# A change to a kernel

A Trainium2 kernel in Tile for eight cores. Each change is traced through the code before it is run; then its result is given, and at the end why.

## The inputs

From the reference program:

~~~python
D_MODEL = 2048
BATCH = 1
SEQ = 256
DEPTH = 2
N_MIXERS = 2
N_LAYERS_A = (DEPTH + 1) // 2
N_LAYERS_B = DEPTH // 2
CHUNK = 128
SGU_WIDTH = D_MODEL
SGU_GROUP = 128
SGU_HEADS = SGU_WIDTH // SGU_GROUP
SSM_WIDTH = D_MODEL
SSM_GROUP = 16
SSM_HEADS = SSM_WIDTH // SSM_GROUP
SSM_STATE = 64
DT_MIN = 1e-3
DT_MAX = 1e-1
FFN_HIDDEN = 5632
CONV_WIDTH = 3
EPS = 1e-6
kernel_name = 'hybrid_sgu_s5_convffn'
_first_inputs = setup_float32
~~~

The reference program's inputs, by name, type and shape, before any split over the cores:

~~~text
x: bfloat16 [1, 256, 2048]
norm_mix_g: bfloat16 [2, 2048]
norm_ffn_g: bfloat16 [2, 2048]
a_w_in: bfloat16 [1, 2048, 4096]
a_g_v: bfloat16 [1, 2048]
a_w_s: bfloat16 [1, 16, 128, 128]
a_b_s: bfloat16 [1, 16, 128]
a_w_out: bfloat16 [1, 2048, 2048]
b_w_in: bfloat16 [1, 2048, 2048]
b_a_re: bfloat16 [1, 128, 64]
b_a_im: bfloat16 [1, 128, 64]
b_log_dt: bfloat16 [1, 128]
b_b_re: bfloat16 [1, 128, 64, 16]
b_b_im: bfloat16 [1, 128, 64, 16]
b_c_re: bfloat16 [1, 128, 16, 64]
b_c_im: bfloat16 [1, 128, 16, 64]
b_d: bfloat16 [1, 2048]
b_w_glu: bfloat16 [1, 2048, 4096]
f_w_up: bfloat16 [2, 2048, 11264]
f_conv_w: bfloat16 [2, 3, 11264]
f_conv_b: bfloat16 [2, 11264]
f_w_down: bfloat16 [2, 5632, 2048]
final_g: bfloat16 [2048]
~~~

## The kernel

This version passes the check below. Parts that the changes do not touch are left out, as marked.

~~~python
import math
from concourse import mybir
import concourse.bass as bass
from concourse.masks import make_identity
BF = mybir.dt.bfloat16
F16 = mybir.dt.float16
F32 = mybir.dt.float32
I32 = mybir.dt.int32
ALU = mybir.AluOpType
ACTF = mybir.ActivationFunctionType
AX = mybir.AxisListType
ET = mybir.EngineType
G8 = [list(range(8))]
EPS = 1e-6
ALLAX = ("core_a", "core_b", "hbm")
HID = 704
FH = 5632
SQD = math.sqrt(2048.0)
TINY = 1e-30
US_TOP = 32768.0
def input_shard_spec():
    return {
# ... lines 23 to 37 left out
def kernel(tc, ins, outs):
    nc = tc.nc
    out = outs[0]
    V, S, P, T = nc.vector, nc.scalar, nc.gpsimd, nc.tensor
# ... lines 42 to 46 left out
    ):
        def psm(shape, dt=F32, name="pm"):
            return pm.tile(shape, dt, name=name, tag="pm")
        def psd(shape, dt=F32, name="pd"):
            return pd.tile(shape, dt, name=name, tag="pd")
        def const(shape, dt, name):
            return cp.tile(shape, dt, name=name)
        def work(shape, dt, name, tag=None, bufs=2):
            return kp.tile(shape, dt, name=name, tag=tag or name, bufs=bufs)
        pid = nc.sync.partition_id()
        bufN = [const([128, 8, 2, 130], F16, f"bufN{h}") for h in range(4)]
        bufH = [[const([128, 8, 2, 128], BF, f"bufH{h}{s}") for s in range(3)] for h in range(2)]
        NST = 12
        gst = [const([128, 8, 1], F32, f"gst{i}") for i in range(NST)]
        shared = [*bufN, *bufH[0], *bufH[1], *gst]
        plain = lambda b: b[:].rearrange("p r m t -> p (r m t)")[:, 0:2048]
        as_rmt = lambda a: a.rearrange("p (r m t) -> p r m t", r=8, m=2)
        usb = [as_rmt(plain(bufN[2 + h])) for h in range(2)]
        gyb = [as_rmt(plain(bufN[h]).bitcast(BF)) for h in range(2)]
        bufF = [plain(bufN[h]).bitcast(BF).rearrange("p (r f) -> p r f", r=8) for h in range(2)]
        idb = const([128, 128], BF, "idb")
        make_identity(nc, idb[:])
# ... lines 69 to 71 left out
        V.tensor_copy(idh[:], idb[:])
        onf = const([128, 128], F32, "onf")
        V.memset(onf[:], 1.0)
        gmd = const([128, 1], F32, "gmd")
        mhalf = const([128, 1], F32, "mhalf")
# ... lines 77 to 81 left out
        P.memset(nmsg[0][:, :, 0:2], 0.0)
        hres = const([128, 2, 2, 128], F32, "hres")
        htok = const([128, 2, 256], F32, "htok")
        wA = const([128, 16, 768], BF, "wA")
        up0 = const([128, 16, 512], BF, "up0")
        upg = const([128, 16, 448], BF, "upg")
        upv = const([128, 16, 448], BF, "upv")
        dn = const([128, 8, 6, 256], BF, "dn")
        def carver(flat):
            at = [0]
            def carve(shape, dt):
                n = math.prod(shape) * (2 if dt in (F32, I32) else 1)
                a = flat[:, at[0]:at[0] + n]
                at[0] += n
                assert at[0] <= flat.shape[1], at
                if dt != BF:
                    a = a.bitcast(dt)
                if len(shape) == 1:
                    return a
                names = "abcde"[:len(shape)]
                return a.rearrange(f"p ({' '.join(names)}) -> p {' '.join(names)}", **dict(zip(names, shape)))
            return carve
        in_upv = carver(upv[:].rearrange("p k c -> p (k c)"))
        in_dn = carver(dn[:].rearrange("p r i c -> p (r i c)"))
        pend = []
        def wload(dst, src, depth=4):
            i = nc.sync.dma_start(dst, src)
            if len(pend) >= depth:
                tc.add_manual_dep(i.ins, pend[-depth].ins.name, mybir.DependencyInfo(mybir.DependencyClass.Sync, mybir.DependencyReason.DATA), reason="paced weights")
            pend.append(i)
        kpc = lambda a: a.rearrange("(k p) c -> p k c", p=128)
        def load_up(l, depth, part=slice(0, 4)):
            wu = ins["f_w_up"]
            for dst, c0, n in ((up0[:, :, 0:256], 0, 256), (up0[:, :, 256:512], FH, 256), (upg, 256, 448), (upv, FH + 256, 448))[part]:
                for k0 in range(0, 16, 4):
                    wload(dst[:, k0:k0 + 4, :], kpc(wu[l, 128 * k0:128 * k0 + 512, bass.ds(pid * HID + c0, n)]), depth)
        def load_dn(l, depth):
            wd = ins["f_w_down"][l].rearrange("(r q) c -> q r c", r=8)
            for i in range(6):
                n = 128 if i < 5 else 64
                wload(dn[0:n, :, i, :], wd[128 * i:128 * i + n], depth)
        xin = ins["x"]
        xr = [in_upv([2048], BF) for h in range(2)]
        for h in range(2):
            nc.sync.dma_start(xr[h], xin[0, 128 * h:128 * h + 128, :])
        w_in = ins["a_w_in"]
        for c0, s0 in ((256, 2048), (0, 0)):
            for k0 in range(0, 16, 8):
                wload(wA[:, k0:k0 + 8, c0:c0 + 256], kpc(w_in[0, 128 * k0:128 * k0 + 1024, bass.ds(pid * 256 + s0, 256)]), 8)
        wload(wA[:, :, 512:768], kpc(ins["a_w_out"][0]), 8)
        gr4 = const([64, 128], BF, "gr4")
        for i, nm in enumerate(("norm_mix_g", "norm_ffn_g")):
            S.dma_start(gr4[32 * i:32 * i + 32, :], ins[nm][:].rearrange("l (k p) -> (l k) p", p=128))
        wsr = const([128, 2, 128], BF, "wsr")
        S.dma_start(wsr[:], ins["a_w_s"][0].rearrange("h t s -> t h s"))
        gvb = const([128, 256], BF, "gvb")
        S.dma_start(gvb[:], ins["a_g_v"][0, :].partition_broadcast(128))
        gr = const([8, 128], BF, "gr")
        bsr = const([2, 128], BF, "bsr")
        S.dma_start(bsr[:], ins["a_b_s"][0])
        a3 = const([8, 2, 128], BF, "a3")
        ldt = const([8, 2], BF, "ldt")
        P.dma_start(a3[:, 0, :], ins["b_a_re"][0].rearrange("(q e) p -> q (e p)", e=2))
        P.dma_start(a3[:, 1, :], ins["b_a_im"][0].rearrange("(q e) p -> q (e p)", e=2))
        P.dma_start(ldt[:], ins["b_log_dt"][0].rearrange("(q e) -> q e", e=2))
        P.dma_start(gr[6:8, :], ins["b_d"][0, :].rearrange("(k p) -> k p", p=128))
        xsh = in_upv([2, 256], BF)
        braw = in_dn([2, 8, 16], BF)
        craw = in_dn([2, 2, 64], BF)
        cwr = const([16, 768], BF, "cwr")
        fcw, fcb = ins["f_conv_w"], ins["f_conv_b"]
        def late_loads():
            for ri, nm in enumerate(("re", "im")):
                P.dma_start(braw[:, ri], ins["b_b_" + nm][0].rearrange("(q e) p c -> (e p) q c", e=2))
                P.dma_start(craw[:, ri], ins["b_c_" + nm][0].rearrange("(t g) c p -> (g c) t p", t=2))
            pidp = nc.gpsimd.partition_id()
            P.dma_start(xsh, xin[0, :, bass.ds(pidp * 256, 256)].rearrange("(h p) c -> p h c", p=128))
            for i, (nm, l) in enumerate((("norm_ffn_g", 0), ("norm_mix_g", 1), ("norm_ffn_g", 1))):
                P.dma_start(gr[2 * i:2 * i + 2, :], ins[nm][l, bass.ds(pidp * 256, 256)].rearrange("(k p) -> k p", p=128))
            P.dma_start(cwr[0:12, 0:704], fcw[:].rearrange("l v (g c) -> (l v g) c", g=2)[:, bass.ds(pidp * HID, 704)])
            P.dma_start(cwr[12:16, 0:704], fcb[:].rearrange("l (g c) -> (l g) c", g=2)[:, bass.ds(pidp * HID, 704)])
        load_up(0, 3, slice(0, 3))
        with (
            tc.collective(replica_groups=G8, shared_outs=[b[:] for b in shared], sems=48) as cc,
            tc.manual_schedule(engines={ET.PE, ET.DVE, ET.Activation, ET.Pool}),
        ):
            nsem = [0]
            def allgather(dst, src, pat):
                sem = cc.sems[nsem[0]]
                nsem[0] += 1
                inc = cc.remote_dma_broadcast_einops(dst, src, remote_sem=sem, repeat=pat)
                cc.wait_inc(sem, inc, acquire=[dst])
            nst = [0]
            def gather_stat(st):
                g = gst[nst[0] % NST]
                nst[0] += 1
                allgather(g[:], st, "R p f -> S p R f")
                return g[:].rearrange("p r f -> p (r f)")
            def rsq(src, name, add_eps=True):
                if add_eps:
                    e = work([128, 1], F32, "rsqe")
                    V.tensor_scalar(e[:], src, 2048 * EPS, None, op0=ALU.add)
                    src = e[:]
                r = work([128, 1], F32, name)
                P.tensor_tensor(r[:], src, mhalf[:], op=ALU.pow)
                return r
            def bcast_cols(r, scale, pool=psd):
                dg = work([128, 128], F32, "dg", tag="m5", bufs=6)
                V.tensor_scalar(dg[:], idf[:], r, scale, op0=ALU.mult, op1=ALU.mult)
                ps = pool([128, 128], name="rb")
                T.matmul(ps[:], onf[:], dg[:], start=True, stop=True)
                return ps
            ga64 = const([64, 1], F32, "ga64")
            V.tensor_reduce(ga64[:], gr4[:], op=ALU.max, axis=AX.X, apply_absolute_value=True)
            ps = psm([1, 64])
            T.transpose(ps[:], ga64[:], idf[0:64, 0:64])
            ps16 = psm([128, 16], BF)
            T.transpose(ps16[:], gr4[0:16, :], idb[0:16, 0:16])
            g16 = const([128, 16], F32, "g16")
# ... lines 201 to 203 left out
            V.tensor_scalar(gm1[:], gm1[:], TINY, None, op0=ALU.max)
            ps = psm([128, 4])
            T.matmul(ps[:], onf[0:1, :], gm1[:], start=True, stop=True)
            gmx = const([128, 8], F32, "gmx")
            V.tensor_copy(gmx[:, 0:4].rearrange("p (l n) -> p n l", l=2), ps[:].rearrange("p (n l) -> p n l", n=2))
            V.reciprocal(gmx[:, 4:8], gmx[:, 0:4])
            S.activation(gmd[:], onf[:, 0:1], ACTF.Exp)
            xT, xsc = [], []
            for h in range(2):
                ss = work([128, 2], F32, "xss")
                j1 = plain(bufH[0][1])
                S.activation(j1[:, 0:1024], xr[h][:, 0:1024], ACTF.Square, accum_out=ss[:, 0:1])
                j2 = plain(bufH[0][2])
                V.scalar_tensor_tensor(j2[:, 0:1024], xr[h][:, 1024:2048], 1.0, xr[h][:, 1024:2048], op0=ALU.mult, op1=ALU.mult, accum_out=ss[:, 1:2])
                s1 = work([128, 1], F32, "xs1")
                V.scalar_tensor_tensor(s1[:], ss[:, 0:1], 2048 * EPS, ss[:, 1:2], op0=ALU.add, op1=ALU.add)
                r = rsq(s1[:], "xrr", False)
                rg = work([128, 1], F32, "xrg")
                V.tensor_scalar(rg[:], r[:], gmx[:, 4:5], SQD, op0=ALU.mult, op1=ALU.mult)
                xsc.append(rg)
            xns = [[in_dn([512], F16) for _ in range(4)] for _ in range(2)]
            def x_norm(h):
                for q in range(4):
                    S.activation(xns[h][q], xr[h][:, 512 * q:512 * q + 512], ACTF.Copy, scale=xsc[h][:])
            def x_turn(h):
                t = plain(bufH[h][0]).bitcast(F16).rearrange("p (k t) -> p k t", k=16)
                for q in range(4):
                    ps = psd([128, 4, 128], F16)
                    for i in range(4):
                        T.transpose(ps[:, i, :], xns[h][q][:, 128 * i:128 * i + 128], idh[:])
                    V.tensor_tensor(t[:, 4 * q:4 * q + 4, :], ps[:], g16[:, 4 * q:4 * q + 4].unsqueeze(2).to_broadcast([128, 4, 128]), op=ALU.mult)
                xT.append(t)
            def warm(n):
                ps = psm([128, 4, 128], name="warm")
                for _ in range(n):
                    T.matmul(ps[:], idb[:], idb[:].unsqueeze(1).to_broadcast([128, 4, 128]), start=True, stop=True)
            s5 = {}
            def s5_prep():
# ... lines 242 to 256 left out
                NM = 9 + 33
# ... lines 258 to 262 left out
                MAGIC = 12582912.0
                def frac(dst, src, tmp):
                    V.tensor_scalar(tmp, src, MAGIC, None, op0=ALU.add)
                    V.tensor_scalar(tmp, tmp, -MAGIC, None, op0=ALU.add)
                    V.tensor_tensor(dst, src, tmp, op=ALU.subtract)
# ... lines 268 to 388 left out
            prep = s5_prep()
            def step(n=1):
                for _ in range(n):
                    next(prep, None)
            def step_to(label):
                while next(prep, label) != label:
                    pass
            vt, vst, ut, ust = [], [], [], []
            def v_part(h):
                psv = psm([128, 256], name="psv")
                for k in range(16):
                    T.matmul(psv[:], xT[h][:, k, :], wA[:, k, 256:512], start=k == 0, stop=k == 15)
                v = in_dn([256], F32)
                S.activation(v[:], psv[:], ACTF.Gelu_apprx_tanh, scale=gmx[:, 0:1])
                st = work([128, 1], F32, "vst")
                vj = work([128, 256], F32, "vj", tag="t1k", bufs=5)
                S.activation(vj[:], v[:], ACTF.Square, accum_out=st[:])
                vst.append(gather_stat(st[:]))
                vt.append(v)
            def u_part(h):
                psu = psm([128, 256], name="psu")
                for k in range(16):
                    T.matmul(psu[:], xT[h][:, k, :], wA[:, k, 0:256], start=k == 0, stop=k == 15)
                u = in_dn([256], F32)
                S.activation(u[:], psu[:], ACTF.Gelu_apprx_tanh, scale=gmx[:, 0:1])
                ut.append(u)
                um = work([128, 1], F32, "um")
                V.tensor_reduce(um[:], u[:], op=ALU.max, axis=AX.X, apply_absolute_value=True)
                V.tensor_scalar(um[:], um[:], sbd[:], TINY, op0=ALU.mult, op1=ALU.max)
                ust.append(gather_stat(um[:]))
            finv = {}
            def spatial(h):
                rv = rsq(reduce1(nc, work, vst[h], ALU.add, "vs1"), "rv")
                vr = work([128, 256], F16, "vr", tag="m5", bufs=6)
                V.tensor_scalar(vr[:], vt[h][:], rv[:], SQD, op0=ALU.mult, op1=ALU.mult)
                bd = reduce1(nc, work, ust[h], ALU.max, "bd")
                f = work([128, 1], F32, "f")
                V.reciprocal(f[:], bd)
                V.tensor_scalar(ut[h][:], ut[h][:], f[:], US_TOP, op0=ALU.mult, op1=ALU.mult)
                ps = psm([128, 256], name="pss")
                for i in range(2):
                    T.matmul(ps[:, 128 * i:128 * i + 128], wsT[:, i, :], vr[:, 128 * i:128 * i + 128], start=True, stop=True)
                sg = work([128, 256], F32, "sg", tag="t1k", bufs=5)
                V.tensor_tensor(sg[:], ps[:], gvb[:], op=ALU.mult)
                us = work([128, 256], F16, "us", tag="m5", bufs=6)
                for i in range(2):
                    sl = slice(128 * i, 128 * i + 128)
                    V.scalar_tensor_tensor(us[:, sl], sg[:, sl], bsT[:, i:i + 1], ut[h][:, sl], op0=ALU.add, op1=ALU.mult)
                ps = psm([128, 2, 128], F16, name="pst")
                for i in range(2):
                    T.transpose(ps[:, i, :], us[:, 128 * i:128 * i + 128], idh[:])
                um = work([128, 2, 128], F16, "usm", tag="m5", bufs=6)
                S.copy(um[:], ps[:])
                allgather(usb[h], um[:], "R p m t -> S p R m t")
                ps = bcast_cols(bd, 1.0 / US_TOP)
                fi = in_dn([128], F32)
                S.copy(fi[:], ps[:])
                finv[h] = fi
            warm(16)
            late_loads()
            x_norm(0)
# ... lines 450 to 452 left out
            step_to("mag")
            ps = psm([128, 2], BF)
            T.transpose(ps[:], bsr[:], idb[0:2, 0:2])
            bsT = const([128, 2], F32, "bsT")
# ... lines 457 to 459 left out
            wl1 = const([128, 2], F32, "wl1")
            V.tensor_reduce(wl1[:], wsr[:], op=ALU.add, axis=AX.X, apply_absolute_value=True)
            V.scalar_tensor_tensor(wl1[:], wl1[:], 46.0, gvm[:], op0=ALU.mult, op1=ALU.mult)
            bab = const([128, 2], F32, "bab")
            V.tensor_reduce(bab[:], bsT[:].unsqueeze(2), op=ALU.max, axis=AX.X, apply_absolute_value=True)
            V.tensor_tensor(wl1[:], wl1[:], bab[:], op=ALU.add)
            sbd = const([128, 1], F32, "sbd")
            V.tensor_reduce(sbd[:], wl1[:], op=ALU.max, axis=AX.X)
# ... lines 468 to 473 left out
            wsT = const([128, 2, 128], BF, "wsT")
            ps = psm([128, 2, 128], BF)
            for i in range(2):
                T.transpose(ps[:, i, :], wsr[:, i, :], idb[:])
            V.tensor_copy(wsT[:], ps[:])
            P.affine_select(out=wsT[:], in_=wsT[:], pattern=[[0, 2], [1, 128]], compare_op=ALU.is_ge, fill=0.0, base=0, channel_multiplier=-1)
            for h in range(2):
                ps = psm([128, 2, 128], BF)
                for m in range(2):
                    T.transpose(ps[:, m, :], xsh[:, h, 128 * m:128 * m + 128], idb[:])
                V.tensor_copy(hres[:, h], ps[:])
            step_to("q")
            step_to("bb")
            u_part(1)
            load_up(0, 3, slice(3, 4))
            ps = psm([128, 8], BF)
            T.transpose(ps[:], gr[:], idb[0:8, 0:8])
            gT = const([128, 8], F32, "gT")
            V.tensor_copy(gT[:], ps[:])
            for i in range(3):
                V.tensor_scalar(gT[:, 2 * i:2 * i + 2], gT[:, 2 * i:2 * i + 2], gmx[:, 5 + i:6 + i], None, op0=ALU.mult)
            V.tensor_copy(cwr[:, 704:768], cwr[:, 640:704])
            ps = psm([128, 6, 16], BF)
            for i in range(6):
                T.transpose(ps[:, i, :], cwr[:, 128 * i:128 * i + 128], idb[0:16, 0:16])
            cw = const([128, 6, 2, 2, 4], F32, "cw")
            for l in range(2):
# ... lines 501 to 503 left out
            for l in range(2):
                V.tensor_scalar(cw[:, :, l, :, 0:3], cw[:, :, l, :, 0:3], gmx[:, 2 * l + 1:2 * l + 2], None, op0=ALU.mult)
            cmx = const([128, 2, 4], F32, "cmx")
            for g in range(2):
                V.tensor_copy(cmx[64 * g:64 * g + 64], cw[64 * g:64 * g + 64, 5, :, g, :])
            step_to("ce")
            step(2)
            warm(4)
            spatial(0)
            warm(4)
            step(1)
            spatial(1)
            warm(6)
            step(3)
            stt, ghs = {}, {}
            def pub_stat(h, gi):
                sq = work([128, 2, 128], F32, "sq", tag="t1k", bufs=5)
                S.activation(sq[:], hres[:, h], ACTF.Square)
                ps = psd([128, 1], name="pst")
                for m in range(2):
                    T.matmul(ps[:], sq[:, m, :], onf[:, 0:1], start=m == 0, stop=m == 1)
                st = work([128, 1], F32, "hst")
                V.tensor_scalar(st[:], ps[:], 256 * EPS, None, op0=ALU.add)
                stt[h] = gather_stat(st[:])
                gh = work([128, 2, 128], F32, "gh")
                for m in range(2):
                    S.activation(gh[:, m, :], hres[:, h, m, :], ACTF.Copy, scale=gT[:, 2 * gi + m:2 * gi + m + 1])
                ghs[h] = gh
            def pub_msg(h, dst):
                r = rsq(reduce1(nc, work, stt[h], ALU.add, "hs1"), "hr", False)
                rb = bcast_cols(r[:], SQD)
                if h == 1:
                    V.tensor_copy(nmsg[1][:, :, 0:2], nmsg[0][:, :, 128:130])
                V.tensor_tensor(nmsg[h][:, :, 2:130], ghs[h][:], rb[:].unsqueeze(1).to_broadcast([128, 2, 128]), op=ALU.mult)
                allgather(dst[:], nmsg[h][:], "R p m t -> S p R m t")
            flat = lambda b: b[:].rearrange("p r m t -> p (r m) t")
            def a_out(h):
                ps = psm([128, 2, 128])
                w = usb[h].rearrange("p r m t -> p (r m) t")
                for m in range(2):
                    for k in range(16):
                        T.matmul(ps[:, m, :], wA[:, k, 512 + 128 * m:640 + 128 * m], w[:, k, :], start=k == 0, stop=k == 15)
                tmp = work([128, 2, 128], F32, "tmp", tag="t1k", bufs=5)
                V.tensor_tensor(tmp[:], ps[:], finv[h].unsqueeze(1).to_broadcast([128, 2, 128]), op=ALU.mult)
                V.tensor_tensor(hres[:, h], hres[:, h], tmp[:], op=ALU.add)
            unfinished = []
            def up_flush():
                while unfinished:
                    unfinished.pop()()
            def up_pair(l, h, i):
                hn = flat(bufN[h])
                if i < 5:
                    if i < 2:
                        wg, wv = up0[:, :, 128 * i:128 * i + 128], up0[:, :, 256 + 128 * i:384 + 128 * i]
                    else:
                        wg, wv = upg[:, :, 128 * i - 256:128 * i - 128], upv[:, :, 128 * i - 256:128 * i - 128]
                    ps = psm([128, 2, 130], name="pup")
                    for a, w in enumerate((wg, wv)):
                        for k in range(16):
                            T.matmul(ps[:, a, :], w[:, k, :], hn[:, k, :], start=k == 0, stop=k == 15)
                    zs = [(ps[:, a, :], cw[:, i, l, a, :]) for a in range(2)]
                else:
                    ps = psm([128, 130], name="pup")
                    for k in range(16):
                        T.matmul(ps[0:64, :], upg[:, k, 384:448], hn[:, k, :], start=k == 0, stop=k == 15)
                        T.matmul(ps[64:128, :], upv[:, k, 384:448], hn[:, k, :], start=k == 0, stop=k == 15)
                    zs = [(ps[:], cmx[:, l, :])]
                accs = [work([128, 128], F32, "acc", bufs=6) for _ in zs]
                for acc, (z, c) in zip(accs, zs):
                    S.activation(acc[:], z[:, 2:130], ACTF.Identity, scale=c[:, 2:3], bias=c[:, 3:4])
                for k in (1, 0):
                    for acc, (z, c) in zip(accs, zs):
                        V.scalar_tensor_tensor(acc[:], z[:, k:k + 128], c[:, k:k + 1], acc[:], op0=ALU.mult, op1=ALU.add)
                th = work([128, 128], F32, "th", bufs=3)
                n = 128 if i < 5 else 64
                gate, tv = accs[0][0:n, :], th[0:n, :]
                S.activation(tv, gate, ACTF.Tanh, scale=0.5)
                up_flush()
                def finish():
                    if i < 5:
                        val = accs[1][:]
                    else:
                        vl = work([64, 128], F32, "vl")
                        V.tensor_copy(vl[:], accs[0][64:128, :])
                        val = vl[:]
                    V.scalar_tensor_tensor(tv, tv, 1.0, gate, op0=ALU.add, op1=ALU.mult)
                    V.tensor_tensor(hm[h][i // 2][0:n, i % 2, :], tv, val, op=ALU.mult)
                    if i % 2:
                        allgather(bufH[h][i // 2][:], hm[h][i // 2][:], "R p m t -> S p R m t")
                unfinished.append(finish)
                if i == 5:
                    up_flush()
            def ffn_down_T(h):
                pss = [psd([128, 128], name=f"pd{m}") for m in range(2)]
                for s in range(3):
                    for m in range(2):
                        for r in range(8):
                            for i in range(2):
                                T.matmul(pss[m][:], dn[:, r, 2 * s + i, 128 * m:128 * m + 128], bufH[h][s][:, r, i, :],
                                         start=s == 0 and r == 0 and i == 0, stop=s == 2 and r == 7 and i == 1)
                for m in range(2):
                    V.tensor_tensor(hres[:, h, m, :], hres[:, h, m, :], pss[m][:], op=ALU.add)
            def ffn_down_tok(h):
                ps = psd([128, 256], name="pdt")
                for s in range(3):
                    for r in range(8):
                        for i in range(2):
                            T.matmul(ps[:], bufH[h][s][:, r, i, :], dn[:, r, 2 * s + i, :],
                                     start=s == 0 and r == 0 and i == 0, stop=s == 2 and r == 7 and i == 1)
                V.tensor_tensor(htok[:, h, :], htok[:, h, :], ps[:], op=ALU.add)
            def s5_in(h):
                ps = psm([128, 2, 128])
                hT = flat(s5["src"][h])[:, :, 2:130]
                for t in range(2):
                    for k in range(16):
                        T.matmul(ps[:, t, :], wA[:, k, 128 * t:128 * t + 128], hT[:, k, :], start=k == 0, stop=k == 15)
                u32 = work([128, 2, 128], F32, "u32")
                V.tensor_scalar(u32[:], ps[:], gmx[:, 2:3], None, op0=ALU.mult)
                ub = work([128, 2, 16, 8], BF, "ub", tag="m5", bufs=6)
                S.activation(ub[:].rearrange("p t k j -> p t (k j)"), ps[:], ACTF.Copy, scale=gmx[:, 2:3])
                sq = [psd([128, 2, 2, 16], name=f"sq{q}") for q in range(4)]
                for t in range(2):
                    for ri in range(2):
                        for j in range(8):
                            for q in range(4):
                                rr = slice(32 * q, 32 * q + 32)
                                T.matmul(sq[q][:, ri, t, :], s5["xT5"][rr, ri, 7 - j, t, :], ub[rr, t, :, j], start=j == 0, stop=j == 7)
                yp = [psm([128, 16, 8], name=f"yp{t}") for t in range(2)]
                for t in range(2):
                    for n in range(8):
                        T.matmul(yp[t][:, :, n:8], s5["kk"][:, n, t, :], ub[:, t, :, 0:8 - n], start=n == 0, stop=False)
                t1 = work([128, 2, 8, 16], F32, "t1", bufs=1)
                t2 = work([128, 2, 8, 16], F32, "t2", bufs=1)
                sp = work([128, 2, 8, 17], F32, "sp", bufs=1)
                gg = work([128, 2, 8, 17], F32, "gg")
                if h == 0:
                    V.memset(sp[:, :, :, 0:1], 0.0)
                else:
                    V.tensor_copy(sp[:, :, :, 0:1], s5["g"][:, :, :, 16:17])
                c0 = 16 * h + 1
                for q in range(4):
                    for ri in range(2):
                        V.tensor_tensor(t1[:, ri, q::4, :], sq[q][:, ri], s5["rotc"][:, q::4, c0:c0 + 16], op=ALU.mult)
                        V.tensor_tensor(t2[:, ri, q::4, :], sq[q][:, ri], s5["rsn"][ri][:, q::4, c0:c0 + 16], op=ALU.mult)
                for ri in range(2):
                    V.tensor_tensor(sp[:, ri, :, 1:17], t1[:, ri], t2[:, 1 - ri], op=ALU.add)
                fl = lambda a: a[:].rearrange("p r q c -> p (r q c)")
                V.tensor_tensor_scan(fl(gg), fl(s5["smul"]), fl(sp), 0.0, ALU.mult, ALU.add)
                s5["g"] = gg
                hb = work([128, 2, 8, 16], BF, "hb", tag="m5", bufs=6)
                c0 = 16 * h
                for ri in range(2):
                    V.tensor_tensor(t1[:, ri], gg[:, ri, :, 0:16], s5["rotc"][:, :, c0:c0 + 16], op=ALU.mult)
                    V.tensor_tensor(t2[:, ri], gg[:, ri, :, 0:16], s5["rsn"][ri][:, :, c0:c0 + 16], op=ALU.mult)
                for ri in range(2):
                    V.tensor_tensor(hb[:, ri], t1[:, ri], t2[:, 1 - ri], op=ALU.subtract)
                s5[h] = (u32, yp, hb)
            def s5_out(h):
                u32, yp, hb = s5[h]
                for t in range(2):
                    for j in range(8):
                        for ri in range(2):
                            for q in range(4):
                                T.matmul(yp[t][32 * q:32 * q + 32, :, j], s5["ye"][:, ri, j, 4 * t + q, :], hb[:, ri, 4 * t + q, :], start=False, stop=j == 7 and ri == 1)
                y = work([128, 2, 128], F32, "y", tag="t1k", bufs=5)
                for t in range(2):
                    V.scalar_tensor_tensor(y[:, t, :], u32[:, t, :], gT[:, 6 + t:7 + t], yp[t][:].rearrange("p k j -> p (k j)"), op0=ALU.mult, op1=ALU.add)
                gy = work([128, 2, 128], BF, "gy", tag="m5", bufs=6)
                S.activation(gy[:], y[:], ACTF.Gelu_apprx_tanh)
                allgather(gyb[h], gy[:], "R p m t -> S p R m t")
            def glu(h):
                yT = gyb[h].rearrange("p r m t -> p (r m) t")
                pg = [psm([128, 2, 128], name=f"pg{gv}") for gv in range(2)]
                for gv in (1, 0):
                    for m in range(2):
                        for k in range(16):
                            c = 256 + 256 * gv + 128 * m
                            T.matmul(pg[gv][:, m, :], wA[:, k, c:c + 128], yT[:, k, :], start=k == 0, stop=k == 15)
                th = work([128, 2, 128], F32, "gth", tag="t1k", bufs=5)
                S.activation(th[:], pg[1][:], ACTF.Tanh, scale=0.5)
                fm = lambda a: a.rearrange("p m t -> p (m t)")
                V.scalar_tensor_tensor(fm(th[:]), fm(th[:]), 1.0, fm(pg[0][:]), op0=ALU.add, op1=ALU.mult)
                V.scalar_tensor_tensor(fm(hres[:, h]), fm(th[:]), 0.5, fm(hres[:, h]), op0=ALU.mult, op1=ALU.add)
            def to_tok(h):
                ps = psd([128, 2, 128], name="ptk")
                for m in range(2):
                    T.transpose(ps[:, m, :], hres[:, h, m, :], idf[:])
                S.copy(htok[:, h, :], ps[:].rearrange("p m t -> p (m t)"))
            def final(h):
                msg = work([128, 256], BF, "fmsg", tag="m5", bufs=6)
                V.tensor_copy(msg[:], htok[:, h, :])
                st = work([128, 1], F32, "fst")
                fj = work([128, 256], F32, "fj", tag="t1k", bufs=5)
                S.activation(fj[:], htok[:, h, :], ACTF.Square, accum_out=st[:])
                allgather(bufF[h], msg[:], "R p f -> S p R f")
                s1 = reduce1(nc, work, gather_stat(st[:]), ALU.add, "fs1")
                r = rsq(s1, "fr")
                rs = work([128, 1], F32, "frs")
                V.tensor_scalar(rs[:], r[:], SQD, None, op0=ALU.mult)
                ot = s5["xT5"][:, h].rearrange("p n t c -> p (n t c)")
                hff = bufF[h].rearrange("p r f -> p (r f)")
                for q in range(4):
                    sl = slice(512 * q, 512 * q + 512)
                    V.scalar_tensor_tensor(ot[:, sl], hff[:, sl], rs[:], gfin[:, sl], op0=ALU.mult, op1=ALU.mult)
                    nc.sync.dma_start(out[0, 128 * h:128 * h + 128, sl], ot[:, sl])
            a_out(0)
            pub_stat(0, 0)
            step(1)
            a_out(1)
            pub_stat(1, 0)
            warm(8)
            step(2)
            pub_msg(0, bufN[0])
            warm(4)
            pub_msg(1, bufN[1])
            warm(8)
            up_pair(0, 0, 0)
            P.memset(dn[64:128, :, 5, :], 0.0)
            load_dn(0, 3)
            wload(wA[:, :, 0:256], kpc(ins["b_w_in"][0]), 2)
            for gv in range(2):
                wload(wA[:, :, 256 + 256 * gv:512 + 256 * gv], kpc(ins["b_w_glu"][0, :, bass.ds(pid * 256 + 2048 * gv, 256)]), 2)
            for i in range(1, 6):
                up_pair(0, 0, i)
                step(2)
            for i in range(6):
                step(2)
                if i == 2:
                    ffn_down_T(0)
                    pub_stat(0, 1)
                if i == 4:
                    pub_msg(0, bufN[2])
                up_pair(0, 1, i)
            load_up(1, 2)
            s5["src"] = [bufN[2], bufN[3]]
            s5_in(0)
            ffn_down_T(1)
            load_dn(1, 2)
            pub_stat(1, 1)
            s5_out(0)
            pub_msg(1, bufN[3])
            s5_in(1)
            glu(0)
            pub_stat(0, 2)
            to_tok(0)
            s5_out(1)
            pub_msg(0, bufN[0])
            glu(1)
            pub_stat(1, 2)
            to_tok(1)
            gfin = s5["ye"][:, 0].rearrange("p a b c -> p (a b c)")
            nc.sync.dma_start(gfin, ins["final_g"][:].partition_broadcast(128))
            up_pair(1, 0, 0)
            pub_msg(1, bufN[1])
            for i in range(1, 6):
                up_pair(1, 0, i)
            for i in range(6):
                if i == 2:
                    ffn_down_tok(0)
                    final(0)
                up_pair(1, 1, i)
            ffn_down_tok(1)
            final(1)
def reduce1(nc, work, src, op, name):
    t = work([128, 1], mybir.dt.float32, name)
    nc.vector.tensor_reduce(t[:], src, op=op, axis=mybir.AxisListType.X)
    return t[:]
~~~

## The check

Each version is built for the chip and then run in the instruction-level simulator with its race detector on. The run must end, and the outputs must be finite and agree with the reference within bounds. A version can fail by a data race, a semaphore race, a deadlock, NaN or inf, wrong values, a read of memory that it has not written, or a refusal by the build. The simulator fills memory that was never written with NaN and refuses most reads of bytes that still belong to an earlier tile. Tile gives a tile its slot at its first write; tiles of one tag take their slots in the order in which the code first writes them, while other ready work may be reordered; a deadlock over slots is found when the kernel is built.

## Change 1, to the kernel above

~~~diff
--- before.py
+++ after.py
@@ -119,7 +119,8 @@
             wd = ins["f_w_down"][l].rearrange("(r q) c -> q r c", r=8)
             for i in range(6):
                 n = 128 if i < 5 else 64
-                wload(dn[0:n, :, i, :], wd[128 * i:128 * i + n], depth)
+                for r in range(0, 8, 4):
+                    wload(dn[0:n, r:r + 4, i, :], wd[128 * i:128 * i + n, r:r + 4], depth)
         xin = ins["x"]
         xr = [in_upv([2048], BF) for h in range(2)]
         for h in range(2):
@@ -148,13 +149,15 @@
         xsh = in_upv([2, 256], BF)
         braw = in_dn([2, 8, 16], BF)
         craw = in_dn([2, 2, 64], BF)
-        cwr = const([16, 768], BF, "cwr")
+        gfo = const([128, 256], BF, "gfo")
+        cwr = in_dn([768], BF)[0:16]
         fcw, fcb = ins["f_conv_w"], ins["f_conv_b"]
         def late_loads():
             for ri, nm in enumerate(("re", "im")):
                 P.dma_start(braw[:, ri], ins["b_b_" + nm][0].rearrange("(q e) p c -> (e p) q c", e=2))
                 P.dma_start(craw[:, ri], ins["b_c_" + nm][0].rearrange("(t g) c p -> (g c) t p", t=2))
             pidp = nc.gpsimd.partition_id()
+            P.dma_start(gfo[:], ins["final_g"][bass.ds(pidp * 256, 256)].partition_broadcast(128))
             P.dma_start(xsh, xin[0, :, bass.ds(pidp * 256, 256)].rearrange("(h p) c -> p h c", p=128))
             for i, (nm, l) in enumerate((("norm_ffn_g", 0), ("norm_mix_g", 1), ("norm_ffn_g", 1))):
                 P.dma_start(gr[2 * i:2 * i + 2, :], ins[nm][l, bass.ds(pidp * 256, 256)].rearrange("(k p) -> k p", p=128))
@@ -515,23 +518,25 @@
             spatial(1)
             warm(6)
             step(3)
-            stt, ghs = {}, {}
-            def pub_stat(h, gi):
+            stt, ghs, sqs, rr = {}, {}, {}, {}
+            def pub_sq(h, gi):
                 sq = work([128, 2, 128], F32, "sq", tag="t1k", bufs=5)
                 S.activation(sq[:], hres[:, h], ACTF.Square)
+                gh = work([128, 2, 128], F32, "gh")
+                for m in range(2):
+                    S.activation(gh[:, m, :], hres[:, h, m, :], ACTF.Copy, scale=gT[:, 2 * gi + m:2 * gi + m + 1])
+                sqs[h], ghs[h] = sq, gh
+            def pub_st(h):
                 ps = psd([128, 1], name="pst")
                 for m in range(2):
-                    T.matmul(ps[:], sq[:, m, :], onf[:, 0:1], start=m == 0, stop=m == 1)
+                    T.matmul(ps[:], sqs[h][:, m, :], onf[:, 0:1], start=m == 0, stop=m == 1)
                 st = work([128, 1], F32, "hst")
                 V.tensor_scalar(st[:], ps[:], 256 * EPS, None, op0=ALU.add)
                 stt[h] = gather_stat(st[:])
-                gh = work([128, 2, 128], F32, "gh")
-                for m in range(2):
-                    S.activation(gh[:, m, :], hres[:, h, m, :], ACTF.Copy, scale=gT[:, 2 * gi + m:2 * gi + m + 1])
-                ghs[h] = gh
+            def pub_r(h):
+                rr[h] = rsq(reduce1(nc, work, stt[h], ALU.add, "hs1"), "hr", False)
             def pub_msg(h, dst):
-                r = rsq(reduce1(nc, work, stt[h], ALU.add, "hs1"), "hr", False)
-                rb = bcast_cols(r[:], SQD)
+                rb = bcast_cols(rr[h][:], SQD)
                 if h == 1:
                     V.tensor_copy(nmsg[1][:, :, 0:2], nmsg[0][:, :, 128:130])
                 V.tensor_tensor(nmsg[h][:, :, 2:130], ghs[h][:], rb[:].unsqueeze(1).to_broadcast([128, 2, 128]), op=ALU.mult)
@@ -550,8 +555,9 @@
             def up_flush():
                 while unfinished:
                     unfinished.pop()()
-            def up_pair(l, h, i):
-                hn = flat(bufN[h])
+            pups = {}
+            def up_mm(l, h, i):
+                hn = flat(bufN[h] if l == 0 else bufN[2 + h])
                 if i < 5:
                     if i < 2:
                         wg, wv = up0[:, :, 128 * i:128 * i + 128], up0[:, :, 256 + 128 * i:384 + 128 * i]
@@ -568,6 +574,9 @@
                         T.matmul(ps[0:64, :], upg[:, k, 384:448], hn[:, k, :], start=k == 0, stop=k == 15)
                         T.matmul(ps[64:128, :], upv[:, k, 384:448], hn[:, k, :], start=k == 0, stop=k == 15)
                     zs = [(ps[:], cmx[:, l, :])]
+                pups[h] = zs
+            def up_post(l, h, i):
+                zs = pups[h]
                 accs = [work([128, 128], F32, "acc", bufs=6) for _ in zs]
                 for acc, (z, c) in zip(accs, zs):
                     S.activation(acc[:], z[:, 2:130], ACTF.Identity, scale=c[:, 2:3], bias=c[:, 3:4])
@@ -593,35 +602,41 @@
                 unfinished.append(finish)
                 if i == 5:
                     up_flush()
-            def ffn_down_T(h):
-                pss = [psd([128, 128], name=f"pd{m}") for m in range(2)]
-                for s in range(3):
-                    for m in range(2):
-                        for r in range(8):
-                            for i in range(2):
-                                T.matmul(pss[m][:], dn[:, r, 2 * s + i, 128 * m:128 * m + 128], bufH[h][s][:, r, i, :],
-                                         start=s == 0 and r == 0 and i == 0, stop=s == 2 and r == 7 and i == 1)
+            dps = {}
+            def dn_T(h, s):
+                if s == 0:
+                    dps[h] = [psd([128, 128], name=f"pd{m}") for m in range(2)]
                 for m in range(2):
-                    V.tensor_tensor(hres[:, h, m, :], hres[:, h, m, :], pss[m][:], op=ALU.add)
-            def ffn_down_tok(h):
-                ps = psd([128, 256], name="pdt")
-                for s in range(3):
                     for r in range(8):
                         for i in range(2):
-                            T.matmul(ps[:], bufH[h][s][:, r, i, :], dn[:, r, 2 * s + i, :],
+                            T.matmul(dps[h][m][:], dn[:, r, 2 * s + i, 128 * m:128 * m + 128], bufH[h][s][:, r, i, :],
                                      start=s == 0 and r == 0 and i == 0, stop=s == 2 and r == 7 and i == 1)
-                V.tensor_tensor(htok[:, h, :], htok[:, h, :], ps[:], op=ALU.add)
-            def s5_in(h):
+            def dn_resid(h):
+                for m in range(2):
+                    V.tensor_tensor(hres[:, h, m, :], hres[:, h, m, :], dps[h][m][:], op=ALU.add)
+            def dn_tok(h, s):
+                if s == 0:
+                    dps[h] = psd([128, 256], name="pdt")
+                for r in range(8):
+                    for i in range(2):
+                        T.matmul(dps[h][:], bufH[h][s][:, r, i, :], dn[:, r, 2 * s + i, :],
+                                 start=s == 0 and r == 0 and i == 0, stop=s == 2 and r == 7 and i == 1)
+            def dn_tok_resid(h):
+                V.tensor_tensor(htok[:, h, :], htok[:, h, :], dps[h][:], op=ALU.add)
+            def s5_u(h):
                 ps = psm([128, 2, 128])
                 hT = flat(s5["src"][h])[:, :, 2:130]
                 for t in range(2):
                     for k in range(16):
                         T.matmul(ps[:, t, :], wA[:, k, 128 * t:128 * t + 128], hT[:, k, :], start=k == 0, stop=k == 15)
-                u32 = work([128, 2, 128], F32, "u32")
-                V.tensor_scalar(u32[:], ps[:], gmx[:, 2:3], None, op0=ALU.mult)
                 ub = work([128, 2, 16, 8], BF, "ub", tag="m5", bufs=6)
                 S.activation(ub[:].rearrange("p t k j -> p t (k j)"), ps[:], ACTF.Copy, scale=gmx[:, 2:3])
-                sq = [psd([128, 2, 2, 16], name=f"sq{q}") for q in range(4)]
+                u32 = work([128, 2, 128], F32, "u32")
+                S.activation(u32[:], ps[:], ACTF.Copy, scale=gmx[:, 2:3])
+                s5[h] = (u32, ub)
+            def s5_states(h):
+                u32, ub = s5[h]
+                sq = [(psd if q < 2 else psm)([128, 2, 2, 16], name=f"sq{q}") for q in range(4)]
                 for t in range(2):
                     for ri in range(2):
                         for j in range(8):
@@ -650,6 +665,10 @@
                 fl = lambda a: a[:].rearrange("p r q c -> p (r q c)")
                 V.tensor_tensor_scan(fl(gg), fl(s5["smul"]), fl(sp), 0.0, ALU.mult, ALU.add)
                 s5["g"] = gg
+                s5[h] = (u32, yp, t1, t2)
+            def s5_rot(h):
+                u32, yp, t1, t2 = s5[h]
+                gg = s5["g"]
                 hb = work([128, 2, 8, 16], BF, "hb", tag="m5", bufs=6)
                 c0 = 16 * h
                 for ri in range(2):
@@ -679,6 +698,9 @@
                         for k in range(16):
                             c = 256 + 256 * gv + 128 * m
                             T.matmul(pg[gv][:, m, :], wA[:, k, c:c + 128], yT[:, k, :], start=k == 0, stop=k == 15)
+                s5["pg", h] = pg
+            def glu_post(h):
+                pg = s5["pg", h]
                 th = work([128, 2, 128], F32, "gth", tag="t1k", bufs=5)
                 S.activation(th[:], pg[1][:], ACTF.Tanh, scale=0.5)
                 fm = lambda a: a.rearrange("p m t -> p (m t)")
@@ -689,81 +711,129 @@
                 for m in range(2):
                     T.transpose(ps[:, m, :], hres[:, h, m, :], idf[:])
                 S.copy(htok[:, h, :], ps[:].rearrange("p m t -> p (m t)"))
-            def final(h):
+            def final_a(h):
                 msg = work([128, 256], BF, "fmsg", tag="m5", bufs=6)
-                V.tensor_copy(msg[:], htok[:, h, :])
+                V.tensor_tensor(msg[:], htok[:, h, :], gfo[:], op=ALU.mult)
                 st = work([128, 1], F32, "fst")
                 fj = work([128, 256], F32, "fj", tag="t1k", bufs=5)
                 S.activation(fj[:], htok[:, h, :], ACTF.Square, accum_out=st[:])
+                stt[h] = gather_stat(st[:])
                 allgather(bufF[h], msg[:], "R p f -> S p R f")
-                s1 = reduce1(nc, work, gather_stat(st[:]), ALU.add, "fs1")
-                r = rsq(s1, "fr")
+            def final_b(h):
+                r = rsq(reduce1(nc, work, stt[h], ALU.add, "fs1"), "fr")
                 rs = work([128, 1], F32, "frs")
                 V.tensor_scalar(rs[:], r[:], SQD, None, op0=ALU.mult)
                 ot = s5["xT5"][:, h].rearrange("p n t c -> p (n t c)")
                 hff = bufF[h].rearrange("p r f -> p (r f)")
-                for q in range(4):
-                    sl = slice(512 * q, 512 * q + 512)
-                    V.scalar_tensor_tensor(ot[:, sl], hff[:, sl], rs[:], gfin[:, sl], op0=ALU.mult, op1=ALU.mult)
+                for q in range(2):
+                    sl = slice(1024 * q, 1024 * q + 1024)
+                    V.tensor_scalar(ot[:, sl], hff[:, sl], rs[:], None, op0=ALU.mult)
                     nc.sync.dma_start(out[0, 128 * h:128 * h + 128, sl], ot[:, sl])
             a_out(0)
-            pub_stat(0, 0)
+            pub_sq(0, 0)
             step(1)
             a_out(1)
-            pub_stat(1, 0)
+            pub_st(0)
+            pub_sq(1, 0)
+            warm(4)
+            pub_st(1)
+            pub_r(0)
+            step(2)
+            warm(6)
+            pub_msg(0, bufN[0])
+            pub_r(1)
+            warm(3)
+            pub_msg(1, bufN[1])
+            step(1)
             warm(8)
-            step(2)
-            pub_msg(0, bufN[0])
-            warm(4)
-            pub_msg(1, bufN[1])
-            warm(8)
-            up_pair(0, 0, 0)
             P.memset(dn[64:128, :, 5, :], 0.0)
             load_dn(0, 3)
             wload(wA[:, :, 0:256], kpc(ins["b_w_in"][0]), 2)
             for gv in range(2):
                 wload(wA[:, :, 256 + 256 * gv:512 + 256 * gv], kpc(ins["b_w_glu"][0, :, bass.ds(pid * 256 + 2048 * gv, 256)]), 2)
-            for i in range(1, 6):
-                up_pair(0, 0, i)
+            def up(l, h, i):
+                up_mm(l, h, i)
+                up_post(l, h, i)
+            for i in range(6):
+                up(0, 0, i)
                 step(2)
-            for i in range(6):
+            for i in range(2):
+                up(0, 1, i)
                 step(2)
-                if i == 2:
-                    ffn_down_T(0)
-                    pub_stat(0, 1)
-                if i == 4:
-                    pub_msg(0, bufN[2])
-                up_pair(0, 1, i)
+            for s in range(3):
+                dn_T(0, s)
+                step(2)
+            dn_resid(0)
+            pub_sq(0, 1)
+            up_mm(0, 1, 2)
+            pub_st(0)
+            up_post(0, 1, 2)
+            up_mm(0, 1, 3)
+            pub_r(0)
+            up_post(0, 1, 3)
+            up_mm(0, 1, 4)
+            pub_msg(0, bufN[2])
+            up_post(0, 1, 4)
+            up(0, 1, 5)
+            step(40)
             load_up(1, 2)
             s5["src"] = [bufN[2], bufN[3]]
-            s5_in(0)
-            ffn_down_T(1)
+            dn_T(1, 0)
+            s5_u(0)
+            s5_states(0)
+            dn_T(1, 1)
+            s5_rot(0)
+            dn_T(1, 2)
+            dn_resid(1)
             load_dn(1, 2)
-            pub_stat(1, 1)
+            pub_sq(1, 1)
             s5_out(0)
+            pub_st(1)
+            warm(8)
+            pub_r(1)
             pub_msg(1, bufN[3])
-            s5_in(1)
             glu(0)
-            pub_stat(0, 2)
+            glu_post(0)
+            pub_sq(0, 2)
+            s5_u(1)
+            pub_st(0)
+            s5_states(1)
+            pub_r(0)
+            s5_rot(1)
             to_tok(0)
+            warm(4)
+            pub_msg(0, bufN[2])
             s5_out(1)
-            pub_msg(0, bufN[0])
+            warm(6)
+            up(1, 0, 0)
+            up(1, 0, 1)
             glu(1)
-            pub_stat(1, 2)
+            glu_post(1)
+            pub_sq(1, 2)
+            up(1, 0, 2)
+            pub_st(1)
+            up(1, 0, 3)
+            pub_r(1)
+            up(1, 0, 4)
             to_tok(1)
-            gfin = s5["ye"][:, 0].rearrange("p a b c -> p (a b c)")
-            nc.sync.dma_start(gfin, ins["final_g"][:].partition_broadcast(128))
-            up_pair(1, 0, 0)
-            pub_msg(1, bufN[1])
-            for i in range(1, 6):
-                up_pair(1, 0, i)
-            for i in range(6):
-                if i == 2:
-                    ffn_down_tok(0)
-                    final(0)
-                up_pair(1, 1, i)
-            ffn_down_tok(1)
-            final(1)
+            pub_msg(1, bufN[3])
+            up(1, 0, 5)
+            up(1, 1, 0)
+            up(1, 1, 1)
+            for s in range(3):
+                dn_tok(0, s)
+            dn_tok_resid(0)
+            up(1, 1, 2)
+            final_a(0)
+            up(1, 1, 3)
+            up(1, 1, 4)
+            final_b(0)
+            up(1, 1, 5)
+            for s in range(3):
+                dn_tok(1, s)
+            dn_tok_resid(1)
+            final_a(1)
+            final_b(1)
 def reduce1(nc, work, src, op, name):
     t = work([128, 1], mybir.dt.float32, name)
     nc.vector.tensor_reduce(t[:], src, op=op, axis=mybir.AxisListType.X)
~~~

### Trace

**Step 1. The hunks, in order.**
- `load_dn`: each of six loads is split in two over `r`, 12 DMAs into `dn`, still paced.
- `gfo` is a new const of 512 bytes; `cwr` moves from a const into `in_dn`, 768 BF elements.
- `late_loads`: `gfo` is loaded from `final_g` at `pidp * 256`.
- `pub_stat` is split into `pub_sq`, `pub_st`; `pub_r` is taken out of `pub_msg`; new dicts `sqs`, `rr`.
- `up_pair` becomes `up_mm` and `up_post`; layer 1 reads `bufN[2 + h]`.
- `ffn_down_*` are split by `s`, with PSUM kept in `dps`.
- `s5_in` is split in three; `u32` goes to ScalarE; `sq[2]`, `sq[3]` come from `psm`.
- `glu` is split; `final` becomes `final_a`/`final_b`, with the gain applied before the gather.
- The main sequence is reordered.

**Step 2. Split `load_dn`.** `wd` is `q r c` with r=8, q=704. Trip i=0: `dn[0:128, 0:4, 0, :]` and then `4:8`, each [128,4,256], both sides equal. Trip i=5: n=64, rows 640 to 703. All eight r are covered. Rows 64:128 of i=5 are zeroed by `P.memset(dn[64:128, :, 5, :], 0.0)`. `pend[-depth]` always names an earlier DMA, so the pacing edges form no cycle.

**Step 3. Does `cwr` inside `dn` get overwritten early?** Its writes are in `late_loads` and `V.tensor_copy(cwr[:, 704:768], cwr[:, 640:704])`; its last readers are the six transposes into `ps[:, i, :]`. All are written before `step_to("ce")`, and `load_dn(0, 3)` comes after both `a_out` calls. The same tile is named, so Tile orders the load after those reads.

Carving: braw 256, craw 256, cwr 768, xns 8×512=4096, v 2×512, u 2×512, fi 2×256, in all 7936 of 12288. `s5_prep` may carve more; it is partly left out, and the total cannot be formed. The shift of 768 elements is 1536 bytes, so 4-byte alignment of later bitcasts holds. Columns 704:768 are copied before they are read, as the tensor copy precedes the transposes.

**Step 4. Is `load_dn` now ahead of a prep step that still reads `braw` or `craw`?** Steps after "ce" and before the load: formerly 2+1+3+1+2=9; now 2+1+3+1+2+1=10. No step moves behind the load. Later, 12+4+6+40 steps exceed the former 22, so the generator ends no sooner than before and `xT5`, `kk`, `ye` exist before `s5_u(0)`.

**Step 5. `gfo`.** `final_g` was formerly broadcast to 2048 columns, so [pidp*256, +256) is in range. `htok[:, h, :]` holds the core's own 256 columns, and `bufF` is `p (r f)`, so core r's gain meets core r's columns. The statistic squares `htok` without the gain. `final_b` multiplies by `rs` only. The result is h·g·r, as before, apart from a bf16 rounding. `gfo` is written by the Pool DMA before any read. Net const space shrinks.

**Step 6. Remote writes over bytes that a peer may still read.** Each write needs a chain from the peer's last read.
- `pub_msg(0, bufN[2])`, second use: the peer's reader is `s5_u(0)`. The sender needs `rr[0]`, thus the peer's statistic, thus the peer's `glu_post(0)`, whose matmuls follow `s5_u(0)` and use its `ub` through `gyb[0]`. Ordered.
- `pub_msg(1, bufN[3])`, second use: the reader is `s5_u(1)`; the statistic follows `glu_post(1)`. Ordered likewise.
- `gyb[0]` over `bufN[0]`: readers `up_mm(0,0,*)`. The sender's `s5_u(0)` needs the peer's `bufN[2]` message, which follows `dn_T(0,2)` there. Ordered. `gyb[1]` over `bufN[1]`: by `dn_T(1,2)` and the `bufN[3]` message.
- `bufF[0]` over `gyb[0]`: the sender's `dn_tok(0,*)` needs the peer's layer-1 `bufH[0]`, which comes from `bufN[2]`, after its `glu(0)`. `bufF[1]`: the peer's `up(1,1,*)` follow its `glu(1)`.
- `bufH[0]` in layer 1 follows the gi=2 messages, after every peer's `dn_T(0,*)`; `bufH[1]` likewise after `dn_T(1,*)`.

Statistics: 4+2+2+2+2=12 uses of 12 `gst` tiles, with no reuse. Gathers: 12 statistics, 2 `usb`, 6 messages, 2 `gyb`, 12 `bufH`, 2 `bufF`, 36 of 48 semaphores, each used once.

**Step 7. Halo columns.** `nmsg[1][:, :, 0:2]` copies from `nmsg[0]`. Order of messages is 0,1 (gi 0), 0,1 (gi 1), 0,1 (gi 2); `pub_msg(1, bufN[3])` for gi 1 stands before the next `pub_msg(0, bufN[2])`. The halo is from the matching norm.

**Step 8. PSUM slots and deadlock.** The pool sizes stand in left-out lines, but the old code kept four `psd` tiles live (`sq`), and two `yp` with two `pg` in `psm` (`s5_in(1)`, then `glu(0)`, then `s5_out(1)`). So each pool has at least four slots, and eight banks allow no more.

At `s5_states(0)`: `dps[1]` holds two `psd`, `sq[0:2]` two more, four. `psm`: `sq[2:4]` two and `yp` two, four; the `s5_u` tile must be released, which needs only the two ScalarE activations placed before. `dps[1]` is not needed to free `sq`; DVE reads of `sq` come in `s5_states` itself.

At `s5_states(1)`: `pg` was read in `glu_post(0)` earlier; `yp(0)` in `s5_out(0)`. Then `warm(4)` needs one `psm`, free once DVE has read `sq[2:4]`. At `glu(1)`: two `pg`, while each `up` has finished its `pup`. During `dn_T(0, s)` with `step(2)`, two `psd` remain for prep; what prep allocates is left out in part.

**Step 9. Open accumulation groups.** `dps[1][m]` stay open across `s5_u`, `s5_states`, `s5_rot`. The Trainium skill's PSUM page says `first_mm` clears bits over its own 2 KiB bank only. Each PSUM tile is padded to a bank, and the slots are distinct, so `sq` starts do not clear them. The row tiles of `sq` have one bank per q.

**Step 10. Work tags.** `t1k` (5): `sq` from `pub_sq(1,1)` lives with `y`, two; `pub_sq(0,0)` with `tmp` and the second `sq`, three. Prep's holdings there are unseen. `m5` (6): `ub`, `hb`, `dg` stay under six. `gh`, `hr`, `u32` (2) alternate and are consumed before a third. `t1`, `t2` (1): read in `s5_rot(0)` before `s5_states(1)` writes them. `s5["g"]` is read in `s5_rot(0)` before being replaced. `acc` (6): at most four live.

**Step 11. Does a deferred `finish` starve a reader?** At `dn_T(0, 0)`, `finish` of (0,1,1) is pending, but `bufH[0]` was sent whole by the flush at i=5. The same holds at `dn_tok(0,*)`, with (1,1,1) pending. `glu(1)` needs `gyb[1]`, already sent in `s5_out(1)`. All cores send in one order.

**Step 12. Names and operands.** `rr = slice(...)` in `s5_states` is local, so the dict `rr` survives. ScalarE reads PSUM legally for `u32`. `pups[h]`, `sqs[h]`, `s5["pg", h]` are set before use. `ot` overlays `xT5`, last read in `s5_states(1)`, before `final_b(0)`.

**Step 13. Weighing.** No fault was found. The riskiest new access is the second message into `bufN[2]`, closed by `rr[0]` depending on `pub_sq(0, 2)` after `glu_post(0)`. What remains is prep's unseen use of slots and of `dn`. The forecast is a pass.

Verdict before the run: it passes the check (chance of passing: 82 in 100).

### Result

The version passed the check.

## Why change 1 passed

A near version deadlocked:

~~~text
concourse.bass_interp.DeadlockException: Deadlock detected!
Tile sq2_1684 (needed by I-1688, InstMatmult from kernel.py::645) is waiting for a slot of tag 'pd' of pool 'pdn' (bufs=4); all of that tag's slots are held by pd0_1611, pd1_1612, sq0_1682, sq1_1683.
If the tiles on a line above must be live at the same time, raise bufs= for their tag or give some of them another tag.
Core 0, ins I-1689, InstMatmult from kernel.py::645 deadlocked waiting for instruction I-1688, InstMatmult from kernel.py::645 to start in instruction I-1689
Core 0, ins I-1690, InstMatmult from kernel.py::645 deadlocked waiting for instruction I-1689, InstMatmult from kernel.py::645 to start in instruction I-1690
[cut]
~~~

From that version to this one:

~~~diff
--- before.py
+++ after.py
@@ -637,5 +637,5 @@
             def s5_states(h):
                 u32, ub = s5[h]
-                sq = [psd([128, 2, 2, 16], name=f"sq{q}") for q in range(4)]
+                sq = [(psd if q < 2 else psm)([128, 2, 2, 16], name=f"sq{q}") for q in range(4)]
                 for t in range(2):
                     for ri in range(2):
~~~

The change opens `dps[1]` before the state matmuls: `dn_T(1, 0)` is followed by `s5_u(0)` and `s5_states(0)`, and the two `psd` tiles end only at `dn_resid(1)`, after `dn_T(1, 2)`. PE issues in written order, so that release lies behind the state matmuls.

With all four `sq` tiles taken from `psd`, six tiles of tag `pd` must be live. The near version's message shows this: `sq2_1684` waits for a slot (`bufs=4`) held by `pd0_1611`, `pd1_1612`, `sq0_1682` and `sq1_1683`. `sq0` and `sq1` cannot finish early, because the loop over `q` is innermost and their later matmuls stand behind the one for `sq2`.

`(psd if q < 2 else psm)` leaves two `sq` beside two `pd` in tag `pd`: four. In `psm`, two `sq` and two `yp` make four, once the two activations in `s5_u` have read its tile. The `psm` size is not printed, but the passing kernel held two `yp(1)` and two `pg` there.

In the passing kernel `s5_in(0)` allocated four `psd` tiles before `ffn_down_T(1)` opened, so four were enough. The rule, that a tile waits at its first write while all slots of its tag are held, until one is released, comes from the message together with the description of the check.

On a chip. No chip run of this version is shown, and a pass in the simulator leaves that open.

The trace in hindsight. The forecast was right, and step 8 decided it: it counted two `dps[1]` and two `sq` in `psd`, and two `sq` and two `yp` in `psm`, and derived four slots from the old code. The message confirms four for tag `pd`.

In step 4, "the generator ends no sooner than before" does not follow from its counts, which point the other way. At `up_mm(0,1,2)` the new code has made 10+12+4+6=32 calls since "ce", against 9+10+6=25 at the old `up_pair(0,1,2)`, so prep may end sooner. Its conclusion that `xT5`, `kk` and `ye` exist in time holds, with 72 calls against 31.

The doubts over prep's slots (steps 8, 10) and carving (step 3) rested on left-out lines; the pass settles them for the build and simulator only.

To carry over. When an accumulation is split and other matmuls are put between its parts, count the PSUM tiles of each tag live at every point between its first matmul and its evacuation. Include the partial sums whose release stands later on the same engine.
